# A change to a kernel

A Trainium2 kernel in raw Bass. Each change is traced through the code before it is run; then its result is given, and at the end why.

## The inputs

From the reference program:

~~~python
D_MODEL = 1024
BATCH = 1
SEQ = 256
DEPTH = 2
GRID_W = 64
CTX_LEN = 256
N_MIXERS = 3
MIX_CONV = 0
MIX_ATTN = 1
MIX_MLSTM = 2
NORM_EPS = 1e-6
FFN_HIDDEN = 2816
CONV_WIDTH = 3
ATTN_HEAD_DIM = 128
ATTN_Q_HEADS = D_MODEL // ATTN_HEAD_DIM
ATTN_KV_HEADS = 2
ATTN_GROUP = ATTN_Q_HEADS // ATTN_KV_HEADS
ATTN_Q_DIM = ATTN_Q_HEADS * ATTN_HEAD_DIM
ATTN_KV_DIM = ATTN_KV_HEADS * ATTN_HEAD_DIM
ATTN_QKV_DIM = ATTN_Q_DIM + 2 * ATTN_KV_DIM
Q_BLOCK = 128
ROPE_THETA = 10000.0
MLSTM_HEADS = 4
MLSTM_DV = D_MODEL // MLSTM_HEADS
MLSTM_DK = MLSTM_DV // 2
MLSTM_CHUNK = 64
MLSTM_KD = MLSTM_HEADS * MLSTM_DK
MLSTM_N_GATES = 4 * MLSTM_HEADS
MLSTM_KVG_DIM = MLSTM_KD + D_MODEL + MLSTM_N_GATES
MLSTM_IN_DIM = MLSTM_KVG_DIM + MLSTM_KD + D_MODEL
N_MEM = 256
D_MIX = D_MODEL
SB_HEADS = 8
SB_HEAD_DIM = (D_MIX // 2) // SB_HEADS
SB_WIDTH = SB_HEADS * SB_HEAD_DIM
SB_BLOCK = 128
RET_HEADS = 4
RET_HEAD_DIM = (D_MIX // 2) // RET_HEADS
RET_WIDTH = RET_HEADS * RET_HEAD_DIM
def setup_inputs(seed=0):
    out = dict(first_inputs(seed))
    for name, value in second_inputs(seed + 1).items():
        if name != "x":
            out[name + "_2"] = value
    return out
def setup_inputs(seed=0):
    import zlib
    import numpy as np
    out = dict(_drawn_inputs(seed))
    spreads = {}
    factors = {'attn_q_g': 6.551,
     'attn_k_g': 6.704,
     'mix_norm_2': 3.548,
     'sb_norm_2': 4.801,
     'ret_norm_2': 5.603,
     'xa_norm_2': 8.0,
     'mem_norm_2': 7.642,
     'peer_norm_2': 8.139,
     'final_norm_2': 32.161}
    for name, (base, spread) in spreads.items():
        noise = np.random.default_rng([zlib.crc32(name.encode()), seed]).standard_normal(out[name].shape)
        drawn = base * np.exp(spread * noise) if base else spread * noise
        out[name] = jnp.asarray(drawn.astype(out[name].dtype))
    for name, factor in factors.items():
        out[name] = (out[name] * factor).astype(out[name].dtype)
    return out
~~~

## The kernel

This version passes the check below. Parts that the changes do not touch are left out, as marked.

~~~python
from contextlib import ExitStack, contextmanager
import numpy as np
P = 128
D = 1024
KD = D // P
TOK = 256
F = 2816
KF = F // P
SLOTS = 4
MOD_UNITS = 144
MOD_TILE = [3, 0, 4, 5, 1, 6, 2, 7]
MOD_BY_PE, MOD_BY_DVE = (1, 4, 6), (0, 2, 3, 5, 7)
# ... lines 13 to 15 left out
UNIT = 1024
UNITS_1 = 4 * (2 * KF + 2 * KD * 2) + 24 + 8 + 12 + 8
UNITS_ROUTED = 28 + 8 + 8 + 16 + 8 + 16 + 4
UNITS_2 = UNITS_ROUTED + 2 * 128
# ... lines 20 to 24 left out
SBH, SBD = 8, 64
RH = 4
XH = 4
PH, PK, NK = 8, 16, 128
SPAN = 384
CTX, LAT = slice(0, TOK), slice(TOK, 2 * TOK)
ROUTING, SPREAD, TRIP = NK // 4, 4, 12
GROUPS = TOK // SPREAD
TRIPS, TRIP_GROUPS = (NK - ROUTING) // TRIP, TRIP * 2 // 3
# ... lines 34 to 40 stand in the diff
UNITS_H = 28
CONSTS = ["ident", "ones", "iota", "zeros"]
CONST_COLS = P * len(CONSTS) + 1
MIX_CONSTS = ["ones64", "tri", "causal", "turn_ret"]
MIX_COLS = P * len(MIX_CONSTS) + 2 * TOK + RH * SPAN
# ... lines 46 to 69 stand in the diff
def tile_out(c):
    return c + 1 + 2 * sum(c >= tiles.stop for tiles in QUERY_TILES)
def scores_out(u, s):
    return query_tiles(u).stop + 2 * u + s + 1
# ... lines 74 to 81 left out
    def next(self, k=1):
        self.n += k
        return self.at(self.n)
# ... lines 85 to 87 left out
def repeat(eng, trips, tallies, per):
    start = {t.name: t.n for t in tallies}
    with eng.Fori(0, trips) as i:
        for t in tallies:
            if per.get(t.name):
                t.loops.append((i, per[t.name]))
        yield i
        went = {t.name: t.n - start[t.name] for t in tallies if t.n != start[t.name]}
        wanted = {name: per.get(name) for name in went}
        assert went == wanted, (went, wanted)
    for t in tallies:
        if per.get(t.name):
            t.loops.pop()
            t.n = start[t.name] + trips * per[t.name]
def two_blocks(nc, io):
# ... lines 103 to 107 left out
    with ctx:
        def sb(name, cols, dt=f32):
# ... lines 110 to 121 left out
        vecs2 = sb("vecs2", VEC2_COLS)
        layer_vecs = sb("layer_vecs", LAYER_VECS)
        stats = sb("stats", 64)
# ... lines 125 to 127 left out
        roots_of, inverse_of, query_scale, key_scale, row_scale = rms[:, 0:4], rms[:, 4:8], rms[:, 8:10], rms[:, 10:12], rms[:, 12:14]
# ... lines 129 to 136 left out
            def take(self, name, cols, dt=f32, **dims):
                start, self.at = self.at, self.at + cols
                assert self.at <= self.end, (name, self.at - self.end)
                tile = nc.alloc_sbuf_tensor_at(name, [P, cols], dt, offset=region + 4 * start)[:, :]
                if dims:
                    (k, n), = dims.items()
                    tile = tile.rearrange(f"p ({k} t) -> p {k} t", **{k: n})
                return tile
# ... lines 145 to 151 left out
        def arena(first=0):
            return Area(arena_at + first, arena_cols - first)
# ... lines 154 to 191 left out
        x2 = area.take("x2", KD * TOK, k=KD)
        h2 = area.take("h2", KD * TOK, k=KD)
# ... lines 194 to 237 left out
        best_p = area.take("best_p", TOK, u32)
        half_u = area.take("half_u", 2 * TOK, u32, a=2)
        area.at += 2 * TOK
# ... lines 241 to 246 stand in the diff
        hot_area_rows = Area(0, HOT)
        hot_rows = hot_area_rows.take("hot_rows", 3 * SPREAD * P, f32r).rearrange("p (c q n) -> p c q n", c=3, q=SPREAD)
        hot_gated = hot_area_rows.take("hot_gated", 4 * SPREAD * P, f32r)\
# ... lines 250 to 271 left out
        after = P * len(MIX_CONSTS)
# ... lines 273 to 275 left out
        ident, ones = const("ident"), const("ones")
        ps_pairs = [ctx.enter_context(nc.psum_tensor(f"bank{n}", [P, 1024], f32)) for n in range(4)]
        ps = [ps_pairs[n // 2][:, n % 2 * 512:(n % 2 + 1) * 512] for n in range(8)]
# ... lines 279 to 291 left out
        def mod_col(layer, sub, kind, tile, stream, n=1):
# ... lines 293 to 301 left out
        raw_full = [sem(f"raw_full{s}") for s in range(SLOTS)]
        unit_used = sem("unit_used")
        for name in [
# ... lines 305 to 317 left out
            "key_scale", "tile_high", "tile_low",
# ... lines 319 to 325 left out
            "score_ready", "max_ready", "exp_ready", "prob_ready", "flipped", "flip_copied", "pv_ready", "o_copied",
            "z_ready", "z_copied", "soft_ready", "stick_in", "stick_summed", "stick_arg", "stick_exp", "broken", "broken_o",
            "ret_scored", "ret_decayed", "ret_o",
            "mixed_ready", "mean_ready", "centred",
            "best_ready", "gate_exp", "choice_ready", "choice_flipped", "picked_ready",
            "rows_ready", "hot_ready", "spread", "spread_kept", "spread_copied",
# ... lines 332 to 338 stand in the diff
        def tallies():
            return {n: Tally(n) for n in S}
        block = ctx.enter_context(nc.Block())
        @block.sync
        def _(sp):
            unit = Tally("unit_used")
            def issue(src, cols=UNIT):
                n = unit.n
                if n >= SLOTS:
                    sp.wait_ge(S["low_ready"], unit.value(1 - SLOTS))
                sp.dma_start(raw[:, n % SLOTS * UNIT:n % SLOTS * UNIT + cols], src).then_inc(raw_full[n % SLOTS], 16)
                unit.next()
            def stream(src, count, first=0):
                start = 0
                while unit.n < SLOTS and start < count:
                    issue(src[first + start])
                    start += 1
                trips = (count - start) // 8
                if trips:
                    with repeat(sp, trips, [unit], {"unit_used": 8}) as i:
                        for s in range(8):
                            issue(src[first + (i * 8 + (start + s))])
                for n in range(start + 8 * trips, count):
                    issue(src[first + n])
# ... lines 363 to 368 left out
            def mod_load(s, unit):
                sp.dma_start(mod_raw[:, s * UNIT:(s + 1) * UNIT], io["mod_w"][unit]).then_inc(mod_full[s], 16)
            sp.dma_start(vecs, io["vecs"]).then_inc(cond_loaded, 16)
            sp.dma_start(cond_row, io["cond_rows"]).then_inc(cond_loaded, 16)
            for s in range(8):
                mod_load(s, s)
            sp.dma_start(consts[:, :], io["consts"]).then_inc(x_loaded, 16)
            sp.dma_start(x1[:, :, CTX], io["ctx"]).then_inc(x_loaded, 16)
            sp.dma_start(x1[:, :, LAT], io["x"]).then_inc(x_loaded, 16)
            by_pe, by_dve = Tally("mod_used_pe"), Tally("mod_used_dve")
            by_dve.n = JUNK + len(MOD_BY_DVE)
            for s in range(8):
                if s in MOD_BY_PE:
                    sp.wait_ge(S["mod_used_pe"], by_pe.next())
                else:
                    sp.wait_ge(S["mod_used_dve"], by_dve.next())
# ... lines 385 to 387 left out
            sp.dma_start(vecs2[:, :], io["vecs2"]).then_inc(loaded, 16)
            sp.dma_start(tables_a, io["tables_a"]).then_inc(loaded, 16)
            for n in range(4):
# ... lines 391 to 393 left out
                if n == 3:
                    stream(io["qkv"], 12)
                    stream(io["attn_o"], 8)
                for half in range(2):
                    begun = SLOTS if n == half == 0 else 0
# ... lines 399 to 405 stand in the diff
                stream(io["xa_q"], 8, layer * 8)
                stream(io["xa_o"], 8, layer * 8)
                for u in range(4):
                    for c in query_tiles(u):
                        issue(io["peer_q"][layer * 16 + c])
                    issue(io["keys"][layer * 4 + u], 512)
                stream(io["experts"], NK, layer * 256)
                def acts_load(pair, slot, stored=1):
                    if stored:
                        sp.wait_ge(S[f"spilled{slot}"], spilled[slot].next(16 * stored))
                    sp.dma_start(acts_in[:, 2 * slot:2 * slot + 2, :], acts_dram[pair]).then_inc(S[f"acts_back{slot}"], 16)
# ... lines 417 to 420 left out
                sp.wait_ge(S["weighted"], weighted.next(2))
                acts_load(2, 0, 0)
                with repeat(sp, NK // 4 - 2, [unit, *spilled], {"unit_used": 4, "spilled0": 16, "spilled1": 16}) as i:
                    for n in range(4):
                        issue(io["experts"][i * 4 + (layer * 256 + (NK + 8 + n))])
                        if n % 2:
                            acts_load(i * 2 + (3 + n // 2), 1 - n // 2)
                sp.wait_ge(S["weighted"], weighted.next(NK - 6))
# ... lines 429 to 438 stand in the diff
            T = tallies()
            all_t = list(T.values())
            def low_part(slot):
                col = slice(slot * UNIT, (slot + 1) * UNIT)
                pool.wait_ge(S["high_ready"], T["high_ready"].next())
                pool.tensor_tensor(low[:, col], raw[:, col], high[:, col].bitcast(f32), ALU.subtract)\
                    .then_inc(S["low_ready"], 1)
            def low_parts(units):
                with repeat(pool, units // SLOTS, all_t, {"high_ready": SLOTS}):
                    for slot in range(SLOTS):
# ... lines 449 to 455 stand in the diff
                low_parts(UNITS_H - SLOTS)
                pool.wait_ge(S["head_ready"], T["head_ready"].next(4))
                for slot in range(SLOTS):
                    low_part(slot)
                low_parts(UNITS_POOL - UNITS_H - SLOTS)
                T["high_ready"].next(UNITS_2 - UNITS_POOL)
        @block.tensor
        def _(pe):
            T = tallies()
            all_t = list(T.values())
            unit = T["unit_used"]
            def take():
                slot = unit.n % SLOTS
                pe.wait_ge(S["low_ready"], unit.next())
                return [part[:, slot * UNIT:(slot + 1) * UNIT] for part in (high, low)]
# ... lines 471 to 500 left out
            def wait(name, k=1):
                pe.wait_ge(S[name], T[name].next(k))
            def stay_busy(n, bank):
                for _ in range(n):
                    pe.matmul(ps[bank][:, P:2 * P], ident, ones, start=True, stop=True)
            def norm_sums(sq, cols, gathered=True, alone=True):
                def add(k):
# ... lines 508 to 521 left out
            def norm_scale(cols, alone=True, late=False):
                if alone and not late:
                    stay_busy(*FILL_INVERSE)
                wait("inverted")
                for c in range((cols.stop - cols.start) // P):
                    mm = pe.matmul(ps[7][:, c * P:(c + 1) * P], inverse_of[:, c:c + 1].to_broadcast([P, P]), ident,
                                   start=True, stop=True)
                mm.then_inc(S["scale_ready"], 1)
                if alone:
                    stay_busy(*((2, 6) if late else FILL_TILE[cols.stop - cols.start]))
            def norm(sq, cols):
                norm_sums(sq, cols)
                norm_scale(cols)
# ... lines 535 to 540 left out
                    wait("normed", per_tile)
# ... lines 542 to 549 left out
                T["normed"].next(per_tile * (KD - KD // 2))
# ... lines 551 to 612 left out
                T["evacuated"].next(token_tiles)
# ... lines 614 to 731 left out
            for c in range(8):
                mm = pe.matmul(ps[4 + c // 4][:, c % 4 * P:(c % 4 + 1) * P], head_inverse[:, c:c + 1].to_broadcast([P, P]),
                               ident, start=True, stop=True)
# ... lines 735 to 741 left out
            wait("head_ready")
            turn_queries(2, 7)
            query(7)
            def last_queries():
# ... lines 746 to 748 left out
                mm.then_inc(S["head_summed"], 1)
            T["evacuated"].next(QH + KVH)
            wait("head_ready", 2)
            project_rows([ps[2 + s][:, 0:KVH * HD] for s in range(4)], pair_rows(h1_hi, h1_lo), KVH * HD, between=last_queries)
            T["evacuated"].next(4)
            wait("head_ready", 2)
# ... lines 755 to 763 left out
            whole = slice(0, TOK)
            T["squared"].next(KD)
            def layer_sums():
                wait("gathered")
                pe.wait_ge(S["squared"], T["squared"].value())
                for k in (0, KD - 1):
                    for c in range(2):
# ... lines 771 to 777 stand in the diff
                def between_first(u, first):
                    if u == 1:
                        layer_sums()
                    if u == 2:
                        norm_scale(whole, alone=False)
# ... lines 783 to 801 left out
                wait("mix_loaded", 16)
                for hd in range(SBH):
                    if hd >= 4:
                        wait("z_copied")
# ... lines 806 to 909 left out
                evacuated, split = T["evacuated"].n, T["split"].n + KD
# ... lines 911 to 913 left out
                            wait("tile_low", KD)
# ... lines 915 to 933 left out
                def hidden(e):
                    wait("gelu_done")
                    project(ps[e % 2][:, 0:TOK], h)
                def spread(g):
                    wait("hot_ready")
                    wait("spread_copied")
# ... lines 940 to 943 left out
                    mm.then_inc(S["spread"], 1)
# ... lines 945 to 947 left out
                wait("choice_ready")
                for a in (2, 0, 1):
                    for s in range(2):
                        mm = pe.transpose(ps[4 + a][:, s * P:(s + 1) * P], choice[:, a, s * P:(s + 1) * P], ident)
                    mm.then_inc(S["choice_flipped"], 1)
# ... lines 953 to 958 left out
                def output(b, first=False, last=False):
                    wait("weighted")
                    w = take()
                    for s in range(2):
                        for half in range(2):
                            mm = paired3(ps[4 + 2 * s + half][:, :],
# ... lines 965 to 973 stand in the diff
                    output(m % 2, first=(m == 0))
# ... lines 975 to 982 stand in the diff
                wait("rows_copied", 2)
                for k in range(KD):
                    flip_rows(0, k)
                wait("rows_copied")
                for k in range(KD):
                    if k == KD // 2:
                        wait("row_copied")
                    mm = flip_rows(1, k)
                    if k % 2:
# ... lines 992 to 1000 stand in the diff
            all_t = list(T.values())
            def wait(name, k=1):
                act.wait_ge(S[name], T[name].next(k))
            def refill():
# ... lines 1005 to 1010 left out
                act.activation(high[:, slot * UNIT:(slot + 1) * UNIT], raw[:, slot * UNIT:(slot + 1) * UNIT], ACT.Copy)\
                    .then_inc(S["high_ready"], 1)
            def used(k=1):
                for n in range(k):
                    wait("unit_used")
                    refill()
            T["gelu_done"].n = 2
            T["spread"].n = 2
            def square(x, sq, k, cols):
                act.activation(sq[:, k, cols], x[:, k, cols], ACT.Square).then_inc(S["squared"], 1)
# ... lines 1021 to 1036 left out
            def roots(cols):
                wait("summed")
                n = (cols.stop - cols.start) // P
                act.activation(roots_of[:, 0:n], ps[6][:, 0:n], ACT.Sqrt, bias=eps, scale=1.0 / D).then_inc(S["rooted"], 1)
            def shift(layer, sub, streams):
                wait("vectors_ready")
                for k in range(KD):
                    for cols, stream in streams:
                        wait("scaled")
                        out = h1_hi[:, k, cols] if len(streams) == 2 else h3_hi[:, k, :]
                        act.activation(out, h1[:, k, cols], ACT.Identity,
                                       bias=mod_col(layer, sub, 0, k, stream)).then_inc(S["normed"], 1)
# ... lines 1049 to 1084 left out
            def softmax_heads(items, scale, keys, out, n_out, ahead=None):
# ... lines 1086 to 1093 left out
                def exponentials(n):
                    wait("max_ready")
                    act.activation(probs[:, n % 2, 0:keys], score_bank(n)[:, 0:keys], ACT.Exp,
                                   bias=stats[:, 2 + n % 2:3 + n % 2], scale=scale(n),
                                   accum_out=stats[:, 4 + n % 2:5 + n % 2]).then_inc(S["exp_ready"], 1)
# ... lines 1099 to 1150 left out
            def heads_to_sbuf(parts, first):
                for u, (out, squared) in enumerate(parts):
# ... lines 1153 to 1155 left out
                    act.activation(by_halves(squared), bank, ACT.Square).then_inc(S["evacuated"], 1)
                    refill()
            def head_root(first, n):
                wait("head_summed")
                act.activation(head_roots[:, first:first + n], ps[6][:, first:first + n], ACT.Sqrt, bias=eps, scale=1.0 / HD)\
                    .then_inc(S["head_rooted"], 1)
# ... lines 1162 to 1169 left out
            for s in range(4):
                act.activation(av[:, s, :], ps[2 + s][:, 0:KVH * HD], ACT.Copy).then_inc(S["evacuated"], 1)
            T["evacuated"].next(14)
            softmax_heads([(h, qt) for h in range(QH) for qt in range(2)], lambda n: head_inverse[:, 8 + n:9 + n], 512,
                          lambda h, qt: ao_hi[:, h:h + 1, qt * P:(qt + 1) * P], 1)
            residual_squares(x1, squares1, LAT, 1)
# ... lines 1176 to 1182 stand in the diff
                act.dma_start(tables_m, io["tables_m"]).then_inc(S["mix_loaded"], 16)
                used(6)
                wait("mem_loaded", 16)
                squares(mem_raw, mem_squares, whole)
                used(4)
# ... lines 1188 to 1192 left out
                for c in range(4):
                    used(1)
                    wait("evacuated")
                    act.activation(r_g[:, c, :], r_g[:, c, :], ACT.Silu).then_inc(S["gate_ready"], 1)
                act.preload_act_table_set("natural_log_exp_and_others")
                for hd in range(SBH):
                    wait("z_ready")
                    act.activation(z[:, hd * SPAN:(hd + 1) * SPAN], ps[hd % 4][:, 0:SPAN], ACT.Copy, scale=SBD ** -0.5)\
                        .then_inc(S["z_copied"], 1)
                for half in range(2):
                    wait("z_copied", 4)
                    part = slice(half * 4 * SPAN, (half + 1) * 4 * SPAN)
                    act.activation(soft[:, part], z[:, part], ACT.Abs).then_inc(S["act_step"], 1)
                    wait("act_step")
                    act.activation(soft[:, part], soft[:, part], ACT.Exp, scale=-1.0).then_inc(S["act_step"], 1)
                    wait("act_step")
                    act.activation(soft[:, part], soft[:, part], ACT.Ln, bias=1.0).then_inc(S["soft_ready"], 1)
                def memory_keys(c, bank):
                    wait("unit_used")
                    act.activation(by_halves(x_k[:, c, :]), unpaired(ps[bank][:, 0:TOK]), ACT.Copy).then_inc(S["evacuated"], 1)
# ... lines 1213 to 1270 left out
                def tile_high(k):
                    wait("scaled")
                    act.activation(h2_hi[:, k, :], h2[:, k, :], ACT.Copy).then_inc(S["tile_high"], 1)
                for u in range(4):
# ... lines 1275 to 1286 left out
                    for s in range(2):
                        act.activation(scores[:, s, 4 * u:4 * u + 4, :],
                                       ps[key_bank(u) + s][:, :].rearrange("p (c k) -> p c k", c=4), ACT.Copy,
                                       scale=key_scale[:, s:s + 1])\
# ... lines 1291 to 1316 left out
                wait("best_ready")
                act.activation(choice[:, 2, :], choice[:, 2, :], ACT.Exp).then_inc(S["gate_exp"], 1)
# ... lines 1319 to 1322 left out
                for a, out in ((2, gates_of), (0, picked[:, 1, :]), (1, picked[:, 0, :])):
                    wait("choice_flipped")
                    act.activation(out, ps[4 + a][:, 0:TOK], ACT.Copy).then_inc(S["picked_ready"], 1)
                def keep_spread(g, first):
                    wait("spread")
                    sums = ps_pairs[1 + g % 2][:, :].rearrange("p (q n a) -> p a n q", q=SPREAD, a=2)
                    act.activation(weight_of[:, :, bass.ds(first, SPREAD)], sums[:, 0], ACT.Copy).then_inc(S["spread_kept"], 1)
# ... lines 1330 to 1339 left out
                with repeat(act, TRIPS - 1, all_t, {"unit_used": TRIP, "gelu_done": TRIP, "spread": TRIP_GROUPS,
                                                    "spilled0": 4 * TRIP, "spilled1": 4 * TRIP}) as i:
                    trip(i)
                trip(TRIPS - 1, last=True)
                for n in range(2):
                    T[f"spilled{n}"].next(16)
# ... lines 1346 to 1352 stand in the diff
                    act.activation(y_rows[:, 0, half * 512:(half + 1) * 512], ps[4 + half][:, :], ACT.Copy)\
                        .then_inc(S["rows_copied"], 1)
                wait("unit_used")
                act.activation(y_rows[:, 1, 0:512], ps[6][:, :], ACT.Copy).then_inc(S["rows_copied"], 1)
                refill()
                for b in range(4):
                    T["residual_added"].next()
# ... lines 1360 to 1370 stand in the diff
            all_t = list(T.values())
            def wait(name, k=1):
                dve.wait_ge(S[name], T[name].next(k))
            def mark(ins):
                ins.then_inc(S["dve_step"], 1)
                T["dve_step"].next()
            def settle():
                dve.wait_ge(S["dve_step"], T["dve_step"].value())
            def hold():
                dve.memset(idle[:, 13:14], 0.0)
            def invert(n):
                wait("rooted")
                dve.reciprocal(inverse_of[:, 0:n], roots_of[:, 0:n]).then_inc(S["inverted"], 1)
            def norm(x, h, cols, gains, done, split=None, inverted=False, last_low=False, kept_low=False):
                if not inverted:
                    invert((cols.stop - cols.start) // P)
                if kept_low:
                    low_parts(1)
                wait("scale_ready")
                for k in range(KD):
                    if last_low and k == 1:
                        low_parts(1)
                    for c, g in gains(k):
                        dve.scalar_tensor_tensor(out=h[:, k, c], in0=x[:, k, c], scalar=g,
                                                 in1=ps[7][:, c.start - cols.start:c.stop - cols.start],
                                                 op0=ALU.mult, op1=ALU.mult).then_inc(S[done], 1)
                    if split and k >= 1:
                        split(k - 1)
                if split:
                    split(KD - 1)
# ... lines 1401 to 1410 left out
            def low_parts(units):
                for _ in range(units):
                    slot = T["high_ready"].n % SLOTS
                    col = slice(slot * UNIT, (slot + 1) * UNIT)
                    wait("high_ready")
                    lower(low[:, col], raw[:, col], high[:, col]).then_inc(S["low_ready"], 1)
# ... lines 1417 to 1489 left out
            def late_sum(slot, u, stream):
                dve.wait_ge(S["late_used"], T["late_used"].next())
                dve.tensor_tensor_reduce(out=late_junk,
                                         in0=late_raw[:, (2 * slot + u) * UNIT:(2 * slot + u + 1) * UNIT], in1=cond_rows[:, stream, :],
                                         scale=1.0, scalar=0.0, op0=ALU.mult, op1=ALU.add,
                                         accum_out=mod_sums[:, 0, 2 * u + stream:2 * u + stream + 1])\
# ... lines 1496 to 1513 left out
                    dve.tensor_copy(by_halves(x2[:, o, :]), total).then_inc(S["residual_added"], 1)
# ... lines 1515 to 1554 left out
            for half in range(2):
                c = 16 * half
                units = list(enumerate(MOD_BY_DVE))
                for turn in ([[(u, s, stream) for u, s in units] for stream in range(2)] if half == 0 else
# ... lines 1559 to 1561 left out
                    for u, s, stream in turn:
# ... lines 1563 to 1565 left out
                        dve.tensor_tensor_reduce(out=mod_junk[:, n * UNIT:(n + 1) * UNIT],
                                                 in0=mod_raw[:, s * UNIT:(s + 1) * UNIT], in1=cond_rows[:, stream, :],
                                                 scale=1.0, scalar=0.0, op0=ALU.mult, op1=ALU.add,
                                                 accum_out=mod_sums[:, half, 2 * u + stream:2 * u + stream + 1])\
# ... lines 1570 to 1596 left out
            def modulated(layer, sub, cols, streams, **first):
                def split(k):
# ... lines 1599 to 1673 left out
                dve.tensor_tensor(part, part, tmp, ALU.add).then_inc(S["head_ready"], 1)
# ... lines 1675 to 1680 left out
                dve.tensor_tensor(part, part, tmp, ALU.add).then_inc(S["head_ready"], 1)
# ... lines 1682 to 1699 left out
            wait("head_rooted")
# ... lines 1701 to 1713 left out
            assert T["high_ready"].n == UNITS_1 + SLOTS
            whole = slice(0, TOK)
            def plain(x, parts, first, h=h2):
                def split(k):
                    wait("normed")
# ... lines 1719 to 1726 stand in the diff
                mark(dve.reciprocal(row_scale, roots_of[:, 0:2]))
                wait("scale_ready")
                mark(dve.tensor_copy(inverse_tile, ps[7][:, 0:TOK]))
# ... lines 1730 to 1748 left out
                wait("rooted")
                dve.reciprocal(inverse_of[:, 0:2], roots_of[:, 0:2]).then_inc(S["inverted"], 1)
                for c in range(4):
                    scaled_tile(r_qk[:, 4 + c, :], c)
                wait("scale_ready")
# ... lines 1754 to 1788 left out
                        dve.tensor_tensor(diag(soft, hd), diag(soft, hd), mask, ALU.mult).then_inc(S["stick_in"], 1)
# ... lines 1790 to 1796 left out
                    dve.tensor_tensor(stick[:, col], ps[hd % 4][:, 0:SPAN], z[:, col], ALU.add).then_inc(S["stick_arg"], 1)
# ... lines 1798 to 1862 left out
                    dve.wait_ge(S["evacuated"], T["evacuated"].at(evacuated + tile_out(c)))
                    lower(by_halves(p_q_lo[:, c, :]), unpaired(ps[c % 4][:, 0:TOK]), by_halves(p_q_hi[:, c, :]))\
                        .then_inc(S["split"], 1)
                def tile_low(k):
                    wait("tile_high")
                    lower(h2_lo[:, k, :], h2[:, k, :], h2_hi[:, k, :]).then_inc(S["tile_low"], 1)
                def best_16(values, src, where, groups, between=None):
                    step = iter(range(5))
                    def end():
# ... lines 1872 to 1982 left out
                    dve.tensor_tensor(out, sums[:, 1], out, ALU.add).then_inc(S["spread_copied"], 1)
                    T["spread_copied"].next()
                hold()
                with repeat(dve, TRIPS, all_t, {"spread": TRIP_GROUPS, "hot_ready": TRIP_GROUPS, "rows_ready": TRIP_GROUPS,
                                                "spread_kept": TRIP_GROUPS, "spread_copied": TRIP_GROUPS}) as i:
                    for e in range(TRIP):
# ... lines 1989 to 1994 left out
                        if e % 3 < 2:
                            wait("hot_ready")
                def weigh(m, j):
                    if m % 2 == 0:
                        wait(f"acts_back{m // 2 % 2}", 16)
                    b = m % 2
                    for out in (weighed_hi[:, b, :], weighed[:, b, :]):
                        mark(dve.tensor_tensor(out, acts_in[:, m % 4, :], weight_of[:, j, :], ALU.mult))
                    settle()
                    lower(weighed_lo[:, b, :], weighed[:, b, :], weighed_hi[:, b, :]).then_inc(S["weighted"], 1)
                dve.wait_ge(S["spread_copied"], T["spread_copied"].value(2))
# ... lines 2006 to 2008 left out
                dve.wait_ge(S["low_ready"], T["high_ready"].value())
                hold()
                with repeat(dve, NK // 4 - 1, all_t, {"unit_used": 4, "dve_step": 8, "high_ready": 4,
                                                      "acts_back0": 16, "acts_back1": 16}) as i:
                    for m in range(4):
# ... lines 2014 to 2031 stand in the diff
                                      x2[:, 2 * b:2 * b + 2, :], ALU.add).then_inc(S["residual_added"], 1)
                    own_residual(1)
                    if b:
                        next_tiles(b - 1)
                next_tiles(3)
                wait("squared", 3)
# ... lines 2038 to 2041 left out
                mark(dve.tensor_tensor(squares0[:, 0, :], squares0[:, 0, :], squares0[:, 1, :], ALU.add))
                wait("squared")
                settle()
                mark(dve.tensor_tensor(squares0[:, 0, :], squares0[:, 0, :], squares0[:, 6, :], ALU.add))
# ... lines 2046 to 2052 stand in the diff
        "ident": np.eye(P),
        "ones": np.ones((P, P)),
        "ones64": (i[:, None] // SBD == i[None, :] // SBD),
        "tri": i[:, None] >= i[None, :],
# ... lines 2057 to 2060 left out
    for name, half in (("turn_axial", 32), ("turn_ret", 64)):
# ... lines 2062 to 2100 left out
def columns(v):
    return v.reshape(-1, P).T
def features(x):
    return np.ascontiguousarray(x.T.reshape(KD, P, -1).transpose(1, 0, 2))
def kernel(**inputs):
# ... lines 2106 to 2114 left out
    experts = np.empty((2, NK, 2, P, UNIT), np.float32)
# ... lines 2116 to 2121 left out
    per_layer = [columns(np.concatenate([a[n][l] for n in
                 ("mix_norm_2", "sb_norm_2", "ret_norm_2", "xa_norm_2", "mem_norm_2", "peer_norm_2")])) for l in range(2)]
    vecs = np.concatenate([
        twice(columns(a["mod_b"])), twice(columns(a["norm_g"])), columns(a["conv_k"]), columns(a["attn_q_g"]),
        columns(a["attn_k_g"]),
        np.stack([columns(a["c"]), columns(a["c_ctx"])], axis=2).reshape(P, 16)], axis=1)
    consts, tables_a, tables_m = constant_columns()
    early, late = mod_units(a["mod_w"])
    arrays = {
# ... lines 2131 to 2137 stand in the diff
        "mem": features(a["mem_2"][0]),
        "cond_rows": np.concatenate([a["c"].reshape(1, D), a["c_ctx"].reshape(1, D)], axis=1),
        "mod_w": early,
# ... lines 2141 to 2159 left out
        "experts": ordered.reshape(512, P, UNIT),
    }
    nc = bacc.Bacc("TRN2", target_bir_lowering=False, num_devices=1, dynamic_dma_scratch_size=1024)
    feeds, io = {}, {}
    for name, array in arrays.items():
# ... lines 2165 to 2171 stand in the diff
~~~

## The check

Each version is built for the chip and then run in the instruction-level simulator with its race detector on. The run must end, and the outputs must be finite and agree with the reference within bounds. A version can fail by a data race, a semaphore race, a deadlock, NaN or inf, wrong values, a read of memory that it has not written, or a refusal by the build. The simulator fills memory that was never written with NaN and refuses most reads of bytes that still belong to an earlier tile. The race detector takes semaphore waits and drains, with what follows from them, as order. Queue order serves between TensorE's matmuls and transposes, except in the row-tile case below; on another engine it does not order a compute instruction's write after an earlier compute instruction's read, whatever the distance. It also counts as data races, when nothing orders them, two engines on one PSUM bank and 32-partition quadrant, reads included; two matmuls from different row tiles of one tiling mode into one bank and quadrant; and two Pool instructions in which different Q7 cores both read or both write the same 16 partitions, the cores being counted from each operand's start partition. A wait on an engine's compute instruction covers its earlier compute instructions. Most reads of SBUF or PSUM bytes last written under another tensor's name are refused, padding included.

## Change 1, to the kernel above

~~~diff
--- before.py
+++ after.py
@@ -34,7 +34,6 @@
 PAIRS = NK // 2
 UNITS_POOL = UNITS_ROUTED + NK
 FILL_SQUARES, FILL_INVERSE = {512: (5, 7), 256: (2, 7)}, (3, 7)
-FILL_END = 32
 FILL_TILE = {512: (8, 6), 256: (4, 6)}
 FILL_WEIGHED = 11
 FILL_FIRST = 5
@@ -46,24 +45,8 @@
 V_MODB, V_NORMG, V_CONVK, V_QG, V_KG, V_C = 0, 288, 384, 408, 409, 410
 VEC_COLS = 426
 LAYER_VECS = 40
-V_FINAL = 2 * LAYER_VECS
-VEC2_COLS = V_FINAL + 8
-PER_LAYER = {
-    "unit_used": UNITS_2, "mem_loaded": 16, "mix_loaded": 16, "x2_stored": 16, "x2_back": 16, "residual_added": 2 * KD + 4, "evacuated": 68,
-    "squared": 3 * KD + 2 + 4, "gathered": 4, "summed": 4, "rooted": 4, "inverted": 3, "scale_ready": 3, "normed": 4 * KD,
-    "z_ready": SBH, "z_copied": SBH, "soft_ready": 2, "stick_in": SBH, "stick_summed": SBH, "stick_arg": SBH,
-    "stick_exp": SBH, "broken": 1, "broken_o": 1,
-    "head_turned": 4, "head_ready": 4, "ret_scored": RH, "ret_decayed": RH, "ret_o": 1,
-    "head_summed": 3, "head_rooted": 2, "head_inverted": 2, "head_scaled": 2, "mean_ready": 1, "centred": 1, "mixed_ready": 1,
-    "score_ready": 2 * XH, "max_ready": 2 * XH, "exp_ready": 2 * XH, "prob_ready": 2 * XH, "flipped": 2 * XH,
-    "flip_copied": 2 * XH, "pv_ready": 2 * XH, "o_copied": 2 * XH,
-    "best_ready": 1, "gate_exp": 1, "choice_ready": 1, "choice_flipped": 3, "picked_ready": 3,
-    "rows_ready": GROUPS, "hot_ready": GROUPS, "spread": GROUPS, "spread_kept": GROUPS, "spread_copied": GROUPS,
-    "spilled0": 8 * PAIRS, "spilled1": 8 * PAIRS, "acts_back0": 8 * PAIRS, "acts_back1": 8 * PAIRS,
-    "gelu_done": NK, "weighted": NK,
-    "rows_done": 1, "rows_copied": 3, "row_copied": 1, "rows_flipped": 4, "act_step": 4 + SBH, "dve_step": 607, "high_ready": UNITS_2, "low_ready": UNITS_2,
-    "key_scale": 1, "tile_high": KD, "tile_low": KD, "split": 4 * KD + 2 * XH + 16, "gate_ready": 4, "scaled": 2 * KD,
-}
+LAYERS = 2
+VEC2_COLS = LAYERS * LAYER_VECS
 QUERY_TILES = (range(0, 5), range(5, 9), range(9, 16), range(16, 16))
 def query_tiles(u):
     return QUERY_TILES[u]
@@ -241,6 +224,10 @@
         choice = area.take("choice", 3 * TOK, a=3)
         weight_of = arena().take("weight_of", NK * TOK, j=NK)
         y_rows = arena(4096).take("y_rows", 2 * D, s=2)
+        rows_out = arena(2048).take("rows_out", 2 * D, s=2)
+        gain_rows = arena(6144).take("gain_rows", D)
+        square_rows = arena(7168).take("square_rows", 4 * 512, n=4)
+        row_parts, row_bias, row_roots, row_inverse = [stats[:, 52 + c:52 + c + n] for c, n in ((0, 4), (4, 2), (6, 2), (8, 2))]
         h2_hi = h2_area.take("h2_hi", KD * TOK, f32r, k=KD)
         h2_lo = h2_area.take("h2_lo", KD * TOK, f32r, k=KD)
         hot = Area(0, HOT).take("hot", HOT)
@@ -332,7 +319,7 @@
             "spilled0", "spilled1", "acts_back0", "acts_back1",
             "gelu_done", "weighted", "rows_done", "rows_copied", "row_copied", "rows_flipped",
             "act_step", "dve_step",
-            "out_ready", "out_stored",
+            "gain_loaded", "row_squared", "row_biased", "row_rooted", "row_inverted", "row_gained", "left_ready", "right_ready", "out_stored",
         ]:
             sem(name)
         S = sems
@@ -399,7 +386,7 @@
                     stream(io["w13"], 2 * HALF - begun, n * 2 * KF + half * 2 * HALF + begun)
                     stream_down(io["w2"][n], half)
             spilled, weighted = [Tally("spilled0"), Tally("spilled1")], Tally("weighted")
-            with repeat(sp, 2, [unit, *spilled, weighted], PER_LAYER) as layer:
+            for layer in range(LAYERS):
                 stream(io["w_in"], 28, layer * 28)
                 stream(io["xa_kv"], 16, layer * 16)
                 stream(io["w_out"], 8, layer * 8)
@@ -429,10 +416,13 @@
                 weighted.next(4)
                 acts_load(PAIRS - 1, 1, 0)
             assert unit.n == UNITS
-            stream(io["experts"], SLOTS)
-            for first, end in ((0, 4), (4, 7), (7, KD)):
-                sp.wait_ge(S["out_ready"], end)
-                sp.dma_start(io["out"][:, first:end, :], h2[:, first:end, :]).then_inc(S["out_stored"], 16)
+            sp.wait_ge(S["left_ready"], 1)
+            sp.wait_ge(S["right_ready"], 1)
+            sp.dma_start(io["out"][0], rows_out[:, 0, :]).then_inc(S["out_stored"], 16)
+            for half, ready in enumerate(("left_ready", "right_ready")):
+                sp.wait_ge(S[ready], 2)
+                sp.dma_start(io["out"][1][:, half * 512:(half + 1) * 512], rows_out[:, 1, half * 512:(half + 1) * 512])\
+                    .then_inc(S["out_stored"], 16)
             sp.wait_ge(S["out_stored"], 48)
         @block.gpsimd
         def _(pool):
@@ -449,7 +439,7 @@
                         low_part(slot)
             T["high_ready"].n = UNITS_1 + SLOTS
             T["head_ready"].n = 5
-            with repeat(pool, 2, all_t, PER_LAYER):
+            for layer in range(LAYERS):
                 pool.wait_ge(S["low_ready"], T["high_ready"].value())
                 for slot in range(SLOTS):
                     low_part(slot)
@@ -771,7 +761,7 @@
                         mm = pe.matmul(ps[6][:, c:c + 1], squares0[:, k, c * P:(c + 1) * P], ones[:, 0:1],
                                        start=(k == c == 0), stop=(k == KD - 1), skip_group_check=True)
                 mm.then_inc(S["summed"], 1)
-            with repeat(pe, 2, all_t, PER_LAYER):
+            for layer in range(LAYERS):
                 def tile_scaled(k):
                     wait("normed")
                     wait("split")
@@ -965,9 +955,10 @@
                                          [part[:, b, s * P:(s + 1) * P] for part in (weighed_hi, weighed_lo)],
                                          [part[:, half * 512:(half + 1) * 512] for part in w], first, last,
                                          skip_group_check=True)
-                        if last and s == 0:
-                            mm.then_inc(S["rows_done"], 1)
-                    mm.then_inc(unit_used, 1)
+                            if last and (layer == LAYERS - 1 or (s, half) == (0, 1)):
+                                mm.then_inc(S["rows_done"], 1)
+                    if not (last and layer == LAYERS - 1):
+                        mm.then_inc(unit_used, 1)
                 pe.wait_ge(S["gelu_done"], T["gelu_done"].value(1))
                 stay_busy(FILL_WEIGHED, 0)
                 for m in range(4):
@@ -975,8 +966,16 @@
                 with repeat(pe, NK // 4 - 2, all_t, {"unit_used": 4, "weighted": 4}):
                     for m in range(4):
                         output(m % 2)
+                wait("x2_back", 16)
+                if layer == LAYERS - 1:
+                    for s in range(2):
+                        for k in range(KD):
+                            pe.matmul(ps[4 + 2 * s + k // 4][:, k % 4 * P:(k % 4 + 1) * P], x2[:, k, s * P:(s + 1) * P], ident,
+                                      start=False, stop=False, skip_group_check=True)
                 for m in range(4):
                     output(m % 2, last=(m == 3))
+                if layer == LAYERS - 1:
+                    break
                 def flip_rows(s, k):
                     return pe.transpose(ps[k // 2][:, k % 2 * TOK + s * P:k % 2 * TOK + (s + 1) * P],
                                         y_rows[:, s, k * P:(k + 1) * P], ident)
@@ -992,9 +991,6 @@
                         mm.then_inc(S["rows_flipped"], 1)
                 T["residual_added"].next(KD // 2)
                 T["squared"].next(4)
-            stay_busy(FILL_END, 6)
-            layer_sums()
-            norm_scale(whole, alone=False)
         @block.scalar
         def _(act):
             T = tallies()
@@ -1176,7 +1172,7 @@
             act.wait_ge(loaded, 32)
             ffn(1, 2, LAT, one, (None, None), x2, squares0, (h2_hi, lambda k: vecs2[:, k:k + 1]))
             whole = slice(0, TOK)
-            with repeat(act, 2, all_t, PER_LAYER) as layer:
+            for layer in range(LAYERS):
                 used(2)
                 roots(whole)
                 act.dma_start(mem_raw, io["mem"]).then_inc(S["mem_loaded"], 16)
@@ -1346,7 +1342,12 @@
                 with repeat(act, NK // 4 - 4, all_t, {"unit_used": 4}):
                     used(4)
                 act.dma_start(x2, x2_dram).then_inc(S["x2_back"], 16)
+                if layer == LAYERS - 1:
+                    act.dma_start(gain_rows, io["final_rows"]).then_inc(S["gain_loaded"], 16)
                 act.preload_act_table_set("sqrt_and_others")
+                if layer == LAYERS - 1:
+                    used(12)
+                    break
                 used(15)
                 wait("rows_done")
                 for half in range(2):
@@ -1360,11 +1361,27 @@
                     act.wait_ge(S["residual_added"], T["residual_added"].value(2))
                     for k in (2 * b, 2 * b + 1):
                         act.activation(h2_hi[:, k, :], x2[:, k, :], ACT.Copy,
-                                       scale=vecs2[:, bass.ds(layer * LAYER_VECS + (LAYER_VECS + k), 1)])\
+                                       scale=vecs2[:, LAYER_VECS + k:LAYER_VECS + k + 1])\
                             .then_inc(S["normed"], 1)
                     act.activation(squares0[:, 2 * b:2 * b + 2, :], x2[:, 2 * b:2 * b + 2, :], ACT.Square)\
                         .then_inc(S["squared"], 1)
-            roots(whole)
+            def row_root(s):
+                wait("row_biased")
+                act.wait_ge(S["row_squared"], 2 * s + 2)
+                act.activation(row_roots[:, s:s + 1], row_parts[:, 2 * s + 1:2 * s + 2], ACT.Sqrt, bias=row_bias[:, s:s + 1],
+                               scale=1.0 / D).then_inc(S["row_rooted"], 1)
+            for n in range(4):
+                wait("rows_done")
+                act.activation(square_rows[:, n, :], ps[4 + n][:, :], ACT.Square, accum_out=row_parts[:, n:n + 1])\
+                    .then_inc(S["row_squared"], 1)
+                if n == 2:
+                    row_root(0)
+            row_root(1)
+            for s in range(2):
+                act.wait_ge(S["row_gained"], 2 * s + 1)
+                wait("row_inverted")
+                act.activation(rows_out[:, s, 0:512], y_rows[:, s, 0:512], ACT.Copy, scale=row_inverse[:, s:s + 1])\
+                    .then_inc(S["left_ready"], 1)
         @block.vector
         def _(dve):
             T = tallies()
@@ -1719,8 +1736,8 @@
                     lower(parts[1][:, k, :], h[:, k, :], parts[0][:, k, :]).then_inc(S["split"], 1)
                 T["scaled"].next(KD)
                 norm(x, h, whole, lambda k: [(whole, layer_vecs[:, first + k:first + k + 1])], "scaled", split)
-            with repeat(dve, 2, all_t, PER_LAYER) as layer:
-                mark(dve.tensor_copy(layer_vecs[:, :], vecs2[:, bass.ds(layer * LAYER_VECS, LAYER_VECS)]))
+            for layer in range(LAYERS):
+                mark(dve.tensor_copy(layer_vecs[:, :], vecs2[:, layer * LAYER_VECS:(layer + 1) * LAYER_VECS]))
                 settle()
                 wait("rooted")
                 dve.reciprocal(inverse_of[:, 0:2], roots_of[:, 0:2]).then_inc(S["inverted"], 1)
@@ -2014,18 +2031,22 @@
                         wait("unit_used")
                         weigh(m + 2, i * 4 + (m + 2))
                         low_parts(1)
-                for m in range(3):
+                for m in range(2):
                     wait("unit_used")
-                    if m < 2:
-                        weigh(m + 2, NK - 2 + m)
-                    low_parts(1)
+                    weigh(m + 2, NK - 2 + m)
+                    if layer < LAYERS - 1:
+                        low_parts(1)
+                if layer == LAYERS - 1:
+                    break
+                wait("unit_used")
+                low_parts(1)
                 wait("unit_used")
                 dve.tensor_copy(y_rows[:, 1, 512:D], ps[7][:, :]).then_inc(S["row_copied"], 1)
                 wait("x2_back", 16)
                 def next_tiles(b):
                     for k in (2 * b, 2 * b + 1):
                         lower_gained(k, x2[:, k, :], (h2_hi, h2_lo),
-                                     vecs2[:, bass.ds(layer * LAYER_VECS + (LAYER_VECS + k), 1)])
+                                     vecs2[:, LAYER_VECS + k:LAYER_VECS + k + 1])
                 for b in range(4):
                     wait("rows_flipped")
                     dve.tensor_tensor(x2[:, 2 * b:2 * b + 2, :], ps[b][:, :].rearrange("p (k t) -> p k t", k=2),
@@ -2046,7 +2067,33 @@
                 settle()
                 dve.memset(idle[:, 11:12], 0.0).then_inc(S["gathered"], 1)
                 low_parts(1)
-            norm(x2, h2, whole, lambda k: [(whole, vecs2[:, V_FINAL + k:V_FINAL + k + 1])], "out_ready")
+            def gained_rows(s, half):
+                n, cols = 2 * s + half, slice(half * 512, (half + 1) * 512)
+                dve.wait_ge(S["row_squared"], n + 1)
+                dve.tensor_tensor(y_rows[:, s, cols], ps[4 + n][:, :], gain_rows[:, cols], ALU.mult).then_inc(S["row_gained"], 1)
+            def row_bias_of(s):
+                dve.wait_ge(S["row_squared"], 2 * s + 1)
+                dve.tensor_scalar(row_bias[:, s:s + 1], row_parts[:, 2 * s:2 * s + 1], 1.0 / D, 1e-6, ALU.mult, ALU.add)\
+                    .then_inc(S["row_biased"], 1)
+            def inverse_row(s):
+                wait("row_rooted")
+                dve.reciprocal(row_inverse[:, s:s + 1], row_roots[:, s:s + 1]).then_inc(S["row_inverted"], 1)
+            def scaled_rows_out(s):
+                dve.wait_ge(S["row_gained"], 2 * s + 2)
+                dve.wait_ge(S["row_inverted"], s + 1)
+                dve.tensor_scalar(rows_out[:, s, 512:D], y_rows[:, s, 512:D], row_inverse[:, s:s + 1], None, ALU.mult)\
+                    .then_inc(S["right_ready"], 1)
+            dve.wait_ge(S["gain_loaded"], 16)
+            row_bias_of(0)
+            gained_rows(0, 0)
+            gained_rows(0, 1)
+            row_bias_of(1)
+            gained_rows(1, 0)
+            inverse_row(0)
+            gained_rows(1, 1)
+            inverse_row(1)
+            scaled_rows_out(0)
+            scaled_rows_out(1)
 def constant_columns():
     i = np.arange(P)
     one = {
@@ -2131,7 +2178,8 @@
         "consts": consts,
         "tables_a": tables_a,
         "tables_m": tables_m,
-        "vecs2": np.concatenate(per_layer + [columns(a["final_norm_2"])], axis=1),
+        "vecs2": np.concatenate(per_layer, axis=1),
+        "final_rows": np.broadcast_to(a["final_norm_2"].reshape(1, D), (P, D)),
         "vecs": vecs,
         "x": features(a["x"][0]),
         "ctx": features(a["ctx"][0]),
@@ -2165,7 +2213,7 @@
         array = np.ascontiguousarray(array)
         feeds[f"in_{name}"] = array
         io[name] = nc.dram_tensor(f"in_{name}", array.shape, mybir.dt.from_np(array.dtype), kind="ExternalInput").ap()
-    io["out"] = nc.dram_tensor("out", (P, KD, TOK), mybir.dt.float32, kind="ExternalOutput").ap()
+    io["out"] = nc.dram_tensor("out", (2, P, D), mybir.dt.float32, kind="ExternalOutput").ap()
     two_blocks(nc, io)
     got = run_bass_kernel_spmd(nc, [feeds], core_ids=[0]).results[0]["out"]
-    return np.ascontiguousarray(np.asarray(got).transpose(2, 1, 0).reshape(1, TOK, D))
+    return np.ascontiguousarray(np.asarray(got).reshape(1, TOK, D))
~~~

### Trace

1. The hunks in order.
- Constants: `FILL_END`, `V_FINAL` and `PER_LAYER` go; `LAYERS = 2`; `VEC2_COLS` becomes 80.
- Tiles: `rows_out`, `gain_rows`, `square_rows` in the arena at columns 2048, 6144, 7168; four slices of `stats` at columns 52 to 61.
- Semaphores: `out_ready` is replaced by eight new names.
- SP, Pool, PE, ACT, DVE: the layer `repeat` becomes a Python loop. SP drops four dummy units and stores `out` in three DMAs.
- PE: a wait on `x2_back`, x2 added into banks 4 to 7 by identity matmuls, four `rows_done` increments in the last layer, then `break`.
- ACT: `gain_rows` load, `used(12)` and `break`, then row squares, roots and left halves.
- DVE: no low parts in the last six weighings' tail, `break`, then gains, biases, inverses and right halves.
- Host: `vecs2` without the final norm, new `final_rows`, `out` as (2, P, D).

2. Do the tallies survive the unrolling? `repeat` asserted `went == wanted` against `PER_LAYER`, so each tally that an engine moved advanced by exactly the per-layer count. A Python loop advances it by the same number. A tally that an engine never moves but reads by `value()` would differ; the printed reads (`gelu_done`, `high_ready`, `squared`, `residual_added`, `spread_copied`, `dve_step`, `unit_used`) are all of moved tallies. Unprinted reads cannot be judged. The inner `repeat` calls still push their own loops.

3. Unit counts in layer 1, weighing phase of 128 outputs. ACT formerly did `used(15)` plus one `wait("unit_used")` and refill after the x2 load, so 112 uses precede that load. Now 112 + 12 = 124. Each use refills the unit four ahead, so 124 uses refill exactly the last four units, and the dropped dummy `stream(io["experts"], SLOTS)` has no reader left.
DVE makes 31 × 4 = 124 low parts in its `repeat`, then none. That equals ACT's 124 refills. The old tail gave 3 + 1 more, matching the four dummies. `low_ready` therefore ends at the number of real units, which is what PE's `take()` needs for the last one.

4. `unit_used` in the tail. DVE waits 124 times in the loop and twice more, to 126, before weighing 126 and 127. PE increments for 127 outputs, all but the very last. ACT needs 124. No engine waits for the missing 128th: `break` leaves before the old waits.

5. Can PE's `wait("x2_back", 16)` stall? PE has issued 4 + 30 × 4 = 124 outputs before it. ACT starts the x2 DMA after 112 uses and then the refills continue without PE's last four outputs. DVE's weighing 124 and 125 needs uses up to 124 at most. The DMA depends on neither, so `x2_back` arrives. In layer 0 the value is 16 and in layer 1 it is 32, each from its own DMA; layer 1's DMA is issued long after layer 0's was awaited. No cycle forms.

6. The x2 matmuls. `x2[:, k, s * P:(s + 1) * P]` is the stationary operand, features by tokens; times `ident` it gives tokens by features in bank 4 + 2s + k//4, columns k%4 · 128. Features lie at k·128 + p by `features`, and token halves match `flip_rows`, which placed `y_rows[:, s, kP..]` at column `s * P`. Both operands are f32, as with the `ident`/`ones` matmuls.
Does `start=False` add? The Trainium skill's PSUM page says a matmul without the first flag adds where the bit is set. `output(..., first=(m == 0))` wrote all 512 columns of each bank, so every bit is set. The sum is residual plus experts, as before.

7. `rows_done`. Layer 0: one increment, at (s, half) = (0, 1), the same matmul as before; ACT waits for 1. Layer 1: increments at (0,0), (0,1), (1,0), (1,1), values 2 to 5; ACT's four `wait("rows_done")` ask for 2, 3, 4, 5. Since the last matmul's `unit_used` is suppressed, no matmul carries two increments.

8. PSUM collisions at the end. ACT reads bank 4 + n only after its own `rows_done`; PE is then in a later bank. DVE reads bank 4 + n after `row_squared` ≥ n + 1, when ACT has finished that bank and may be in n + 1. Engines stay in different banks throughout, as the PSUM page's bank rule asks.

9. Arena overlaps. `weight_of` covers 128 × 256 = 32768 columns from arena 0. So `rows_out` lies over j 8 to 15, `y_rows` 16 to 23, `gain_rows` 24 to 27, `square_rows` 28 to 35.
Is the `gain_rows` DMA early? It is issued after ACT has waited for 112 outputs; output 111 followed `weighted` for weigh 111, which follows `settle()`. Reads of j 24 to 27 are finished. The later three tiles are written after `rows_done`, still further on; DVE's own `y_rows` write follows the `settle()` of each weigh.
Does x2 overlap them? The start of `area` is in left-out lines. x2 and `y_rows` coexist in layer 0. x2 and h2 take 2048 columns each, and the new offsets 2048, 6144 and 7168 fit x2 at 0, but the printed lines do not settle it.

10. First writers. `gain_rows` is filled whole by the DMA and DVE waits `gain_loaded` ≥ 16. `row_parts` is written by `accum_out`, one column each; `row_bias`, `row_roots`, `row_inverse` are written before their reads. `y_rows` halves are rewritten under that name. Columns 52 to 61 lie inside the 64 of `stats`; other users of them in left-out lines cannot be seen.

11. Handshakes by hand. ACT: square 0 (row_squared 1), 1 (2), 2 (3), `row_root(0)` needing row_biased 1 and row_squared 2, square 3 (4), `row_root(1)` needing row_biased 2 and row_squared 4.
DVE: bias 0 at 1, gain (0,0) at 1, gain (0,1) at 2, bias 1 at 3, gain (1,0) at 3, inverse 0 after row_rooted 1, gain (1,1) at 4, inverse 1 after row_rooted 2. Bias 1 needs only square 2, which ACT issues before `row_root(0)`. Nothing waits in a ring.
Is bias 1 taken from the right column? `row_parts[:, 2]` is bank 6, complete at row_squared 3. Yes.

12. Scaling out. `row_gained` counts (0,0), (0,1), (1,0), (1,1) as 1 to 4. ACT's left half waits 2s + 1 and `row_inverted` s + 1; DVE's right half waits 2s + 2 and s + 1, so same-engine reads are semaphored. The root is sqrt(parts/D + parts/D + 1e-6). SP waits left and right 1, then 2 each, and 48 = 3 × 16 for the stores.

13. Remaining hunks. `vecs2` per layer holds 8 + 4 + 4 + 8 + 8 + 8 = 40 columns, so 80 suits. The next-layer gain at `LAYER_VECS + k` is read only in layer 0, where the old expression gave the same. `out` of (2, P, D) reshapes to token s·128 + p. `Copy` with a pointer scale already occurs with `key_scale`; `tensor_scalar` takes f32 scalars, and its `None` second scalar is an ordinary form.

14. Weighing. No fault follows from the printed lines. The riskiest new access is the `gain_rows` load over live `weight_of` bytes, closed by the 112 waits on `unit_used` before it; next come placements in unseen lines (x2 against the new tiles, `stats` columns). The forecast is that the version passes.

Verdict before the run: it passes the check (chance of passing: 83 in 100).

### Result

The version passed the check. It also gave the right result on a Trainium2 chip.

## Why change 1 passed

A near version failed with a data race:

~~~text
PsumBankConflict: PSUM bank conflict (core 0): Activation READ(bank2) and the earlier DVE READ(bank2) both use PSUM bank 4, partitions 0-31, and nothing orders them: the earlier instruction is DVE instruction #4394 and engine Activation is only synchronized with DVE instructions through #4393.
Prior Instruction I-28172 : DVE TensorTensor wait:S[rows_done]>=2 out=[dt.float32@y_rows_115_set:[[2048, 128], [1, 512]]] in=[dt.float32@bank2_set:[[1024, 128], [1, 512]], dt.float32@gain_rows_117_set:[[1024, 128], [1, 512]]] op=AluOpType.mult  update:S[row_gained]++1
[cut]
~~~

From that version to this one (the hunks that bear on the fault; one other is left out):

~~~diff
--- before.py
+++ after.py
@@ -2070,5 +2070,5 @@
             def gained_rows(s, half):
                 n, cols = 2 * s + half, slice(half * 512, (half + 1) * 512)
-                wait("rows_done")
+                dve.wait_ge(S["row_squared"], n + 1)
                 dve.tensor_tensor(y_rows[:, s, cols], ps[4 + n][:, :], gain_rows[:, cols], ALU.mult).then_inc(S["row_gained"], 1)
             def row_bias_of(s):
@@ -2076,19 +2076,21 @@
                 dve.tensor_scalar(row_bias[:, s:s + 1], row_parts[:, 2 * s:2 * s + 1], 1.0 / D, 1e-6, ALU.mult, ALU.add)\
                     .then_inc(S["row_biased"], 1)
-            def scaled_rows_out(s):
+            def inverse_row(s):
                 wait("row_rooted")
                 dve.reciprocal(row_inverse[:, s:s + 1], row_roots[:, s:s + 1]).then_inc(S["row_inverted"], 1)
+            def scaled_rows_out(s):
                 dve.wait_ge(S["row_gained"], 2 * s + 2)
                 dve.wait_ge(S["row_inverted"], s + 1)
                 dve.tensor_scalar(rows_out[:, s, 512:D], y_rows[:, s, 512:D], row_inverse[:, s:s + 1], None, ALU.mult)\
                     .then_inc(S["right_ready"], 1)
-            T["rows_done"].next(LAYERS - 1)
             dve.wait_ge(S["gain_loaded"], 16)
+            row_bias_of(0)
             gained_rows(0, 0)
-            row_bias_of(0)
             gained_rows(0, 1)
+            row_bias_of(1)
             gained_rows(1, 0)
-            row_bias_of(1)
+            inverse_row(0)
             gained_rows(1, 1)
+            inverse_row(1)
             scaled_rows_out(0)
             scaled_rows_out(1)
~~~

The easiest break is at the end, where ACT and DVE both read the expert sums in PSUM. ACT squares `ps[4 + n][:, :]` after `wait("rows_done")`; DVE multiplies the same bank by `gain_rows[:, cols]`. `rows_done` only says that TensorE has finished the bank, so two readers released by it are unordered with each other.

The near version did that: `gained_rows` began with `wait("rows_done")`. With `T["rows_done"].next(LAYERS - 1)` taken first, its first wait was `S[rows_done]>=2`, the value that also releases ACT's first square. The message names an Activation READ(bank2) and that DVE TensorTensor on bank 4, ordered only through #4393, one short of #4394.

Here DVE executes `dve.wait_ge(S["row_squared"], n + 1)`, and ACT's square of bank `4 + n` makes the (n+1)-th increment. DVE therefore enters a bank after ACT's square there has completed, while ACT can be at most in a later one.

The deciding rule is in the check and in the Trainium skill's page "PSUM — Partial Sum Buffer", which measured a collision for a ScalarE read with a VectorE read. On a chip the near version was not run.

The trace in hindsight. The forecast was right. Step 8 decided it: it quotes `row_squared` ≥ n + 1 as what keeps DVE out of ACT's bank, and steps 7 and 11 count the same semaphores correctly. Step 14 ranked the `gain_rows` load as riskiest, but the near run broke at the bank reads.

Step 1 is false in "no low parts in the last six weighings' tail": the tail is `for m in range(2)`, two weighings, and those omit `low_parts(1)` in the last layer. Step 3 is false in "124 uses refill exactly the last four units": with each use refilling the unit four ahead, 124 uses refill 124 units, the fifth to the 128th of the phase, and it is the last four outputs that need no refill; its counts and conclusion stand.

Steps 9 and 10 left x2's place in the arena and other users of `stats` columns 52 to 61 to unseen lines, and step 2 left unprinted tally reads; the pass shows that none makes this version fail the check.

To carry over. When a change lets ScalarE and VectorE both read a finished PSUM bank, check that one waits on the other's read of that bank, since a wait on the matmul alone leaves the two reads unordered.
